# A change to a kernel

A Trainium2 kernel in Tile. Each change is traced through the code before it is run; then its result is given, and at the end why.

## The inputs

From the reference program:

~~~python
D_MODEL = 1024
BATCH = 1
SEQ = 1024
DEPTH = 1
ATT_HEAD_DIM = 64
ATT_HEADS = (D_MODEL // 2) // ATT_HEAD_DIM
ATT_W = ATT_HEADS * ATT_HEAD_DIM
IDX_HEADS = 4
IDX_DIM = 64
TOPK_MAX = 256
Q_BLOCK = 128
HG_KDIM = 128
HG_VDIM = 128
HG_HEADS = (D_MODEL // 2) // HG_VDIM
HG_W = HG_HEADS * HG_VDIM
HG_CHUNK = 64
MIX_W = ATT_W + HG_W
D_FF = 4 * D_MODEL
ROPE_THETA = 10000.0
ALPHA = (2.0 * DEPTH) ** 0.25
BETA = (8.0 * DEPTH) ** -0.25
LN_EPS = 1e-5
RMS_EPS = 1e-6
SPLIT_SIZES = (ATT_W, ATT_W, ATT_W,
               IDX_HEADS * IDX_DIM, IDX_DIM, IDX_HEADS,
               HG_HEADS * HG_KDIM, HG_HEADS * HG_KDIM,
               HG_W, HG_W)
N_IN_COLS = sum(SPLIT_SIZES)
kernel_name = "hymba_dsa_hgrn2_deepnorm"
_drawn_inputs = setup_inputs
def setup_inputs(seed: int = 0) -> dict:
    key = jax.random.key(seed)
    ks = jax.random.split(key, 12)
    f32 = jnp.float32
    x = jax.random.normal(ks[0], (BATCH, SEQ, D_MODEL), f32)
    w_in = jax.random.normal(ks[1], (DEPTH, D_MODEL, N_IN_COLS), f32) * D_MODEL ** -0.5
    w_o = jax.random.normal(ks[2], (DEPTH, MIX_W, D_MODEL), f32) * (MIX_W ** -0.5 * BETA)
    lb_logits = jax.random.normal(ks[3], (DEPTH + 1, HG_HEADS, HG_KDIM), f32) * 0.5
    hg_norm_g = 1.0 + 0.02 * jax.random.normal(ks[4], (DEPTH, HG_HEADS, HG_VDIM), f32)
    ln1_g = 1.0 + 0.02 * jax.random.normal(ks[5], (DEPTH, D_MODEL), f32)
    ln1_b = 0.02 * jax.random.normal(ks[6], (DEPTH, D_MODEL), f32)
    w_up = jax.random.normal(ks[7], (DEPTH, D_MODEL, D_FF), f32) * D_MODEL ** -0.5
    w_down = jax.random.normal(ks[8], (DEPTH, D_FF, D_MODEL), f32) * (D_FF ** -0.5 * BETA)
    ln2_g = 1.0 + 0.02 * jax.random.normal(ks[9], (DEPTH, D_MODEL), f32)
    ln2_b = 0.02 * jax.random.normal(ks[10], (DEPTH, D_MODEL), f32)
    return {"x": x, "w_in": w_in, "w_o": w_o, "lb_logits": lb_logits, "hg_norm_g": hg_norm_g,
            "ln1_g": ln1_g, "ln1_b": ln1_b, "w_up": w_up, "w_down": w_down,
            "ln2_g": ln2_g, "ln2_b": ln2_b}
def setup_inputs(seed=0):
    import zlib
    import numpy as np
    out = dict(_drawn_inputs(seed))
    spreads = {}
    factors = {}
    for name, (base, spread) in spreads.items():
        noise = np.random.default_rng([zlib.crc32(name.encode()), seed]).standard_normal(out[name].shape)
        drawn = base * np.exp(spread * noise) if base else spread * noise
        out[name] = __import__('jax').numpy.asarray(drawn.astype(out[name].dtype))
    for name, factor in factors.items():
        out[name] = (out[name] * factor).astype(out[name].dtype)
    return out
~~~

## The kernel

This version passes the check below.

~~~python
from contextlib import ExitStack
import concourse.bass as bass
import concourse.tile as tile
from concourse import mybir
from concourse._compat import with_exitstack
F32 = mybir.dt.float32
F32R = mybir.dt.float32r
I32 = mybir.dt.int32
U8 = mybir.dt.uint8
I8 = mybir.dt.int8
F16 = mybir.dt.float16
AF = mybir.ActivationFunctionType
OP = mybir.AluOpType
AX = mybir.AxisListType
PSUM = bass.MemoryType.PSUM
DRAM = bass.MemoryType.DRAM
S = 1024
DM = 1024
P = 128
NT = S // P
NK = DM // P
H = 8
HD = 64
IH = 4
GH = 4
DFF = 4096
TOPK = 256
ALPHA = 2.0 ** 0.25
LN_EPS = 1e-5
RMS_EPS = 1e-6
NEG = -1.0e30
OUTCAST = -1.0e38
HUGE = 3.0e38
CQ, CK, CV, CI, CHQ, CHF, CHI, CHG = 0, 512, 1024, 1536, 1860, 2372, 2884, 3396
NI = 324
TC = {"schedule_with_timeline_sim": True}
@with_exitstack
def layer(ctx, tc, x, w_in, w_o, lb_logits, hg_norm_g, ln1_g, ln1_b, w_up, w_down, ln2_g, ln2_b,
          rope_tab, turn_tab, ident_c, causal_c, level_c, block_c, out, probe=None):
    nc = tc.nc
    PE, ACT, DVE, POOL = nc.tensor, nc.scalar, nc.vector, nc.gpsimd
    def dma(dst, src):
        return nc.sync.dma_start(dst, src)
    def rows(ap, c0, c1, k0, nk):
        return ap[k0 * P:(k0 + nk) * P, c0:c1].rearrange("(a p) n -> p a n", p=P)
    def spread(ap, n):
        return bass.AP(tensor=ap.tensor, offset=ap.offset, ap=[[0, P], [1, n]])
    w_in, w_o, w_up, w_down, x = w_in[0], w_o[0], w_up[0], w_down[0], x[0]
    out = out[0]
    base = ctx.enter_context(tc.tile_pool(name="base", bufs=1))
    psum = ctx.enter_context(tc.tile_pool(name="psum", bufs=1, space=PSUM))
    dram = ctx.enter_context(tc.tile_pool(name="dram", bufs=1, space=DRAM))
    def bank(tag, bufs, shape=(P, 512), name="ps"):
        return psum.tile(list(shape), F32, name=name, tag=tag, bufs=bufs)
    def mm_bank(shape=(P, 512)):
        return bank("mm", 4, shape)
    def tr_bank(shape=(P, 4, P)):
        return bank("tr", 2, shape)
    def ou_bank(shape=(P, 512)):
        return bank("ou", 2, shape)
    ident = base.tile([P, P], F32, name="ident")
    dma(ident, ident_c)
    def xt_tile():
        return base.tile([P, 4, NK, P], F32R, name="xt", tag="xt", bufs=4)
    def split_out(hi, lo, src, eng=None):
        first = ACT.activation(hi, src, AF.Copy)
        (eng or DVE).tensor_tensor(lo, src, hi.bitcast(F32), op=OP.subtract)
        return first
    def behind(a, b):
        tc.add_manual_dep(a.ins, b.ins.name, mybir.DependencyInfo(
            mybir.DependencyClass.Sync, mybir.DependencyReason.DATA), reason="order of the work")
    lo_count = [0]
    def weight(srcs, shape, pool_every=2, after=None, halves=False, pool=None):
        raw = (pool or base).tile([P] + shape, F32, name="wraw", tag="wraw", bufs=4 if pool else 2)
        off = 0
        for s in srcs:
            n = s.shape[-1]
            if len(shape) == 2:
                dma(raw[:, :, off:off + n], s)
            else:
                dma(raw[:, off:off + n], s)
            off += n
        w = base.tile([P, 2] + shape, F32R, name="w", tag="w", bufs=5)
        lo_count[0] += 1
        eng = POOL if pool_every and lo_count[0] % pool_every == 0 else DVE
        if halves:
            for a in range(shape[0]):
                hi, lo = [w[:, i, a].rearrange("p (x h d) -> p x h d", x=2, d=32) for i in range(2)]
                split_out(hi, lo, raw[:, a].rearrange("p (h x d) -> p x h d", x=2, d=32), eng)
            return w
        hi = split_out(w[:, 0], w[:, 1], raw, eng)
        if after is not None:
            behind(hi, after)
        return w
    def mm3(ps, ah, al, bh, bl, first, last):
        PE.matmul(ps, ah, bh, start=first, stop=False)
        PE.matmul(ps, ah, bl, start=False, stop=False)
        PE.matmul(ps, al, bh, start=False, stop=last)
    XH = [xt_tile(), xt_tile()]
    XL = [xt_tile(), xt_tile()]
    es_s = ctx.enter_context(ExitStack())
    s_pool = es_s.enter_context(tc.tile_pool(name="s_pool", bufs=1, reuse_waits="tile"))
    score = [s_pool.tile([P, P * (3 + j)], F32, name=f"score{j}") for j in range(6)]
    causal = s_pool.tile([P, 2 * P], F32, name="causal")
    es_t = ctx.enter_context(ExitStack())
    tk = es_t.enter_context(tc.tile_pool(name="tk", bufs=1, reuse_waits="tile"))
    es_a0 = ctx.enter_context(ExitStack())
    a0 = es_a0.enter_context(tc.tile_pool(name="a0", bufs=1, reuse_waits="tile"))
    cs = a0.tile([P, NT, 3, 32], F32, name="cs")
    es_x = ctx.enter_context(ExitStack())
    xp = es_x.enter_context(tc.tile_pool(name="xp", bufs=1, reuse_waits="tile", side="right"))
    es_k = ctx.enter_context(ExitStack())
    def turn_x(t):
        xn = xp.tile([P, DM], F32, name="xn", bufs=5)
        dma(xn, x[t * P:(t + 1) * P, :])
        for g in range(2):
            ps = tr_bank()
            for i in range(4):
                PE.transpose(ps[:, i], xn[:, (4 * g + i) * P:(4 * g + i + 1) * P], ident)
            split_out(XH[t // 4][:, t % 4, 4 * g:4 * g + 4, :], XL[t // 4][:, t % 4, 4 * g:4 * g + 4, :], ps)
    def in_weights(segs, pool_every=1, pool=None):
        n = sum(b - a for a, b in segs)
        return [weight([rows(w_in, a, b, 2 * kp, 2) for a, b in segs], [2, n], pool_every, pool=pool) for kp in range(4)]
    def natural(segs, evac, ws=None):
        n = sum(b - a for a, b in segs)
        ws = ws or in_weights(segs)
        for pr in range(4):
            ps = [mm_bank((P, n)) for _ in range(2)]
            for k in range(NK):
                w = ws[k // 2]
                for i in range(2):
                    t = 2 * pr + i
                    mm3(ps[i], XH[t // 4][:, t % 4, k, :], XL[t // 4][:, t % 4, k, :],
                        w[:, 0, k % 2, :], w[:, 1, k % 2, :], k == 0, k == NK - 1)
            for i in range(2):
                evac(2 * pr + i, ps[i])
            yield
    def turned(c0, dst):
        ws = [weight([rows(w_in, c0, c0 + 512, 2 * kp, 2)], [2, 512], 1, halves=True) for kp in range(4)]
        for g in range(2):
            for i in range(2):
                ps = [mm_bank() for _ in range(2)]
                for k in range(NK):
                    w = ws[k // 2]
                    for b in range(2):
                        sl = slice((2 * b + g) * P, (2 * b + g + 1) * P)
                        mm3(ps[b].rearrange("p (t n) -> p t n", t=4), w[:, 0, k % 2, sl], w[:, 1, k % 2, sl],
                            XH[i][:, :, k, :], XL[i][:, :, k, :], k == 0, k == NK - 1)
                n = slice(i * 512, (i + 1) * 512)
                for b in range(2):
                    u = kq.tile([P, 512], F32, name="ru", bufs=2)
                    v = kq.tile([P, 512], F32, name="rv", bufs=2)
                    DVE.tensor_tensor(u, ps[b], tab[:, 0, n], op=OP.mult)
                    DVE.tensor_tensor(v, ps[1 - b], tab[:, 1, n], op=OP.mult)
                    POOL.tensor_tensor(u, u, v, op=OP.add if b else OP.subtract)
                    parts = kq.tile([P, 2, 512], F32R, name="rparts", bufs=2)
                    split_out(parts[:, 0], parts[:, 1], u)
                    for j in range(2):
                        dma(dst[j, 4 * g:4 * g + 4, b, :, n], parts[:, j].bitcast(F32))
                yield
    def transposed(segs, evac):
        ws = [weight([rows(w_in, a, b, 2 * kp, 2) for a, b in segs], [2, 512], 1) for kp in range(4)]
        for c in range(4):
            ps = [mm_bank() for _ in range(2)]
            for k in range(NK):
                w = ws[k // 2]
                sl = slice(c * P, (c + 1) * P)
                for i in range(2):
                    mm3(ps[i].rearrange("p (t n) -> p t n", t=4), w[:, 0, k % 2, sl], w[:, 1, k % 2, sl],
                        XH[i][:, :, k, :], XL[i][:, :, k, :], k == 0, k == NK - 1)
            for i in range(2):
                evac(c, i, ps[i])
            yield
    first, irs = [], {}
    iqs = ikh = ikl = iw = None
    def idx_evac(t, ps):
        nonlocal iqs, ikh, ikl, iw
        pv = ps[:, :320].rearrange("p (h b d) -> p h b d", h=5, b=2)
        t1 = a0.tile([P, 5, 2, 32], F32, name="rope1", bufs=2)
        t2 = a0.tile([P, 5, 2, 32], F32, name="rope2", bufs=2)
        DVE.tensor_tensor(t1, pv, cs[:, t, 0:1, :].unsqueeze(1).to_broadcast([P, 5, 2, 32]), op=OP.mult)
        for b in range(2):
            DVE.tensor_tensor(t2[:, :, b, :], pv[:, :, 1 - b, :], cs[:, t, 1 + b:2 + b, :].to_broadcast([P, 5, 32]),
                              op=OP.mult)
        if t == 0:
            iqs = a0.tile([P, IH, 768], F32R, name="iqs")
            ikh = a0.tile([P, S], F32R, name="ikh")
            ikl = a0.tile([P, S], F32R, name="ikl")
            iw = a0.tile([P, NT, IH], F32, name="iw")
        rr = a0.tile([P, 5, 2, HD], F32, name="ir", bufs=4)
        for i, eng in enumerate((DVE, POOL)):
            eng.tensor_tensor(rr[:, :, i].rearrange("p h (b d) -> p h b d", b=2), t1, t2, op=OP.add)
        rr = rr.rearrange("p h i d -> p h (i d)")
        first.append(ACT.activation(iw[:, t, :], ps[:, 320:324], AF.Copy, scale=0.0625))
        irs[t] = rr
    def turn_idx(t):
        rr, sl = irs.pop(t), slice(t * P, (t + 1) * P)
        tp = tr_bank((P, P))
        PE.transpose(tp, rr[:, 4], ident)
        split_out(ikh[:, sl], ikl[:, sl], tp)
        if t >= 2:
            sq = slice((t - 2) * P, (t - 1) * P)
            tp = tr_bank()
            for h in range(IH):
                PE.transpose(tp[:, h], rr[:, h], ident)
            ACT.activation(iqs[:, :, sq], tp, AF.Copy)
            DVE.tensor_tensor(iqs[64:, :, sq], tp[64:], iqs[64:, :, sq].bitcast(F32), op=OP.subtract)
    turn_x(0)
    turn_x(1)
    ws = in_weights([(CI, CI + NI)], 2, xp)
    dma(cs, rope_tab)
    ig = natural([(CI, CI + NI)], idx_evac, ws)
    for pr in range(4):
        if pr < 3:
            turn_x(2 * pr + 2)
            turn_x(2 * pr + 3)
        next(ig)
        if pr:
            turn_idx(2 * pr - 2)
            turn_idx(2 * pr - 1)
    es_x.close()
    kq = es_k.enter_context(tc.tile_pool(name="kq", bufs=1, reuse_waits="tile", side="right"))
    tab = kq.tile([P, 2, S], F32, name="tab")
    behind(dma(tab, turn_tab), first[5])
    behind(dma(causal, causal_c), first[7])
    def logits():
        turn_idx(6)
        turn_idx(7)
        for j in range(6):
            t = j + 2
            W = P * (t + 1)
            for h in range(IH):
                for c0 in range(0, W, 512):
                    n = min(512, W - c0)
                    ps = ou_bank()
                    PE.matmul(ps[:, :n], iqs[:, h, j * P:(j + 1) * P], ikh[:, c0:c0 + n], start=True, stop=False)
                    PE.matmul(ps[:, :n], iqs[:, h, j * P:(j + 1) * P], ikl[:, c0:c0 + n], start=False, stop=True)
                    sl = slice(c0, c0 + n)
                    r = kq.tile([P, 512], F32, name="relu", bufs=2)
                    ACT.activation(r[:, :n], ps[:, :n], AF.Relu)
                    if h == 0:
                        DVE.tensor_scalar(score[j][:, sl], r[:, :n], iw[:, t, h:h + 1], None, op0=OP.mult)
                    else:
                        DVE.scalar_tensor_tensor(score[j][:, sl], r[:, :n], iw[:, t, h:h + 1], score[j][:, sl],
                                                 op0=OP.mult, op1=OP.add)
                yield
            POOL.affine_select(score[j][:, t * P:], score[j][:, t * P:], pattern=[[-1, P]], compare_op=OP.is_ge,
                               fill=OUTCAST, base=0, channel_multiplier=1)
    qd = dram.tile([2, H, 2, 32, S], F32, name="qd")
    kd = dram.tile([2, H, 2, 32, S], F32, name="kd")
    vd = dram.tile([S, 512], F32, name="vd")
    NB = 4
    junk = tk.tile([P, S], U8, name="junk")
    equal = tk.tile([P, S], F16, name="equal")
    pos = tk.tile([P, S], F16, name="pos")
    thr = tk.tile([P, 6], F32, name="thr")
    rest = tk.tile([P, 6], F32, name="rest")
    wide = [P * (3 + j) for j in range(6)]
    def reach(j, at, op, res):
        DVE.tensor_scalar(junk[:, :wide[j]], score[j], at, 0.0, op0=op, op1=OP.add, accum_out=res)
    def topk_counts():
        cnt = tk.tile([P, NB], F32, name="cnt")
        cand = tk.tile([P, NB], I32, name="cand")
        acc = tk.tile([P, NB], I32, name="acc")
        cur = thr[:, :NB].bitcast(I32)
        for j in range(NB):
            reach(j, 0.0, OP.is_ge, cnt[:, j:j + 1])
        DVE.tensor_scalar(cur, cnt, float(TOPK), -1.0, op0=OP.is_lt, op1=OP.mult)
        yield
        for b in range(30, -1, -1):
            DVE.tensor_scalar(cand, cur, 1 << b, None, op0=OP.bitwise_xor)
            for j in range(NB):
                reach(j, cand[:, j:j + 1].bitcast(F32), OP.is_ge, cnt[:, j:j + 1])
            DVE.tensor_scalar(acc, cnt, float(TOPK), None, op0=OP.is_ge)
            DVE.copy_predicated(cur, acc, cand)
            yield
    def topk_signs():
        n = 6 - NB
        sjunk = tk.tile([P, S], I8, name="sjunk")
        cnt = tk.tile([P, n], F32, name="scnt")
        cand = tk.tile([P, n], I32, name="scand")
        cur = tk.tile([P, n], I32, name="scur")
        acc = tk.tile([P, n], I32, name="sacc")
        need = tk.tile([P, n], F32, name="need")
        for j in range(n):
            DVE.memset(need[:, j:j + 1], float(2 * TOPK - wide[NB + j]))
        def signs(bias):
            for j in range(n):
                ACT.activation(sjunk[:, :wide[NB + j]], score[NB + j], AF.Sign,
                               bias=0.0 if bias is None else bias[:, j:j + 1], scale=1.0,
                               accum_out=cnt[:, j:j + 1])
        signs(None)
        DVE.tensor_tensor(cnt, cnt, need, op=OP.is_lt)
        DVE.tensor_scalar(cur, cnt, -1.0, None, op0=OP.mult)
        DVE.tensor_scalar(cur, cur, -(1 << 31), None, op0=OP.bitwise_xor)
        yield
        for b in range(30, -1, -1):
            DVE.tensor_scalar(cand, cur, 1 << b, None, op0=OP.bitwise_xor)
            signs(cand.bitcast(F32))
            DVE.tensor_tensor(acc, cnt, need, op=OP.is_ge)
            DVE.copy_predicated(cur, acc, cand)
            yield
        t = thr[:, NB:]
        DVE.tensor_scalar(t.bitcast(I32), cur, -(1 << 31), None, op0=OP.bitwise_xor)
        least = tk.tile([P, n], F32, name="least")
        for j in range(n):
            w = wide[NB + j]
            reach(NB + j, t[:, j:j + 1], OP.is_gt, cnt[:, j:j + 1])
            for c in range(0, w, 512):
                hide = tk.tile([P, 512], F32, name="hide")[:, :min(512, w - c)]
                sc = score[NB + j][:, c:min(w, c + 512)]
                DVE.tensor_scalar(hide, sc, t[:, j:j + 1], HUGE, op0=OP.is_le, op1=OP.mult)
                DVE.tensor_tensor_reduce(hide, hide, sc, 1.0, least[:, j:j + 1] if c else HUGE, op0=OP.add,
                                         op1=OP.min, accum_out=least[:, j:j + 1])
            yield
        DVE.tensor_scalar(acc, cnt, float(TOPK), None, op0=OP.is_ge)
        DVE.copy_predicated(t, acc, least)
        yield
    def select(js):
        for j in js:
            w = wide[j]
            reach(j, thr[:, j:j + 1], OP.is_gt, rest[:, j:j + 1])
            DVE.tensor_scalar(rest[:, j:j + 1], rest[:, j:j + 1], -1.0, float(TOPK), op0=OP.mult, op1=OP.add)
            DVE.tensor_scalar(equal[:, :w], score[j], thr[:, j:j + 1], None, op0=OP.is_equal)
            DVE.tensor_tensor_scan(pos[:, :w], equal[:, :w], equal[:, :w], 0.0, op0=OP.add, op1=OP.max)
            DVE.scalar_tensor_tensor(equal[:, :w], pos[:, :w], rest[:, j:j + 1], equal[:, :w], op0=OP.is_le,
                                     op1=OP.mult)
            DVE.scalar_tensor_tensor(score[j], score[j], thr[:, j:j + 1], equal[:, :w], op0=OP.is_gt, op1=OP.add)
            DVE.tensor_scalar(score[j], score[j], -1.0, -NEG, op0=OP.add, op1=OP.mult)
            yield
    def topk_a():
        yield from topk_counts()
        yield from select(range(NB))
    def topk_b():
        yield from topk_signs()
        yield from select(range(NB, 6))
    level = block = normg = lbs = oml = None
    def hgrn_consts():
        nonlocal level, block, normg, lbs, oml
        level = a1.tile([P, 5, 32], U8, name="level")
        levelf = a1.tile([P, 5, 32], F32, name="levelf")
        dma(levelf, level_c)
        DVE.tensor_copy(level, levelf)
        block = a1.tile([P, 32], F32, name="block")
        dma(block, block_c)
        normg = a1.tile([P, 512], F32, name="normg")
        dma(normg, spread(hg_norm_g, 512))
        lbs = a1.tile([P, 2, GH], F32, name="lbs")
        oml = a1.tile([P, GH], F32, name="oml")
        raw = a1.tile([8, P], F32, name="lbraw")
        dma(raw, lb_logits.rearrange("r h k -> (r h) k"))
        ps = tr_bank((P, 8))
        PE.transpose(ps, raw, ident[:8, :8])
        e = a1.tile([P, 2, GH], F32, name="lbe")
        m = a1.tile([P, GH], F32, name="lbm")
        ACT.activation(e.rearrange("p r h -> p (r h)"), ps, AF.Copy)
        DVE.tensor_tensor(m, e[:, 0], e[:, 1], op=OP.max)
        DVE.tensor_tensor(e, e, m.unsqueeze(1).to_broadcast([P, 2, GH]), op=OP.subtract)
        ACT.activation(e, e, AF.Exp)
        DVE.tensor_tensor(m, e[:, 0], e[:, 1], op=OP.add)
        DVE.reciprocal(m, m)
        DVE.tensor_tensor(lbs[:, 0], e[:, 0], m, op=OP.mult)
        DVE.tensor_scalar(oml, lbs[:, 0], -1.0, 1.0, op0=OP.mult, op1=OP.add)
    def hi_evac(t, ps):
        ACT.activation(HI[:, t, :], ps, AF.Copy)
    hgp = {}
    def hgrn_evac(pair):
        def evac(c, half, ps):
            h = 2 * pair + c // 2
            if c % 2 == 0:
                q = a1.tile([P, 4, P], F32, name="hgq", bufs=5)
                ACT.activation(q.rearrange("p c n -> p (c n)"), ps, AF.Copy)
                hgp[h, half, "q"] = q
            else:
                f = a1.tile([P, 512], F32, name="hgf", bufs=3)
                ACT.activation(f, ps, AF.Sigmoid)
                POOL.tensor_scalar(f, f, oml[:, h:h + 1], lbs[:, 0, h:h + 1], op0=OP.mult, op1=OP.add)
                hgp[h, half, "f"] = f
        return evac
    state = {}
    def rms_scale(ss, n, eps):
        POOL.tensor_scalar(ss, ss, 1.0 / n, eps, op0=OP.mult, op1=OP.add)
        POOL.tensor_tensor(ss, ss, mhalf[:, :1].to_broadcast(list(ss.shape)), op=OP.pow)
    mhalf = base.tile([P, 1], F32, name="mhalf")
    POOL.memset(mhalf, -0.5)
    def hgrn_unit(h, half):
        hg_bank = tr_bank if h % 2 else ou_bank
        q, f = hgp.pop((h, half, "q")), hgp.pop((h, half, "f"))
        kk = a1.tile([P, 4, P], F32, name="hgk", bufs=4)
        kf = kk.rearrange("p c n -> p (c n)")
        qf = q.rearrange("p c n -> p (c n)")
        tot = a1.tile([P, 512], F32, name="hgt", bufs=4)
        A = hgA[half]
        D = a1.tile([P, 4, 32], F32, name="hgD", bufs=4)
        POOL.tensor_scalar(kf, f, -1.0, 1.0, op0=OP.mult, op1=OP.add)
        hs = slice(h * P, (h + 1) * P)
        T, off = [f], 0
        for li in range(7):
            n = 256 >> li
            t2 = T[-1].rearrange("p (b two) -> p b two", two=2)
            T.append(tot[:, off:off + n])
            POOL.tensor_tensor(T[-1], t2[:, :, 0], t2[:, :, 1], op=OP.mult)
            off += n
        def blocks(m, n, at, by):
            lv = hg_bank((P, 4, n))
            for c in range(4):
                for i in at:
                    PE.matmul(lv[i:i + m, c], kk[:, c, i:i + m], q[:, c, i + by:i + by + n], start=True, stop=True)
            return lv
        lv = blocks(32, 32, range(0, P, 32), 0)
        DVE.tensor_tensor(qf, qf, f, op=OP.mult)
        DVE.tensor_tensor(D, lv, block.unsqueeze(1).to_broadcast([P, 4, 32]), op=OP.mult)
        yield
        for li in range(7):
            m = 1 << li
            nb = 256 // m
            if li < 5:
                lv = blocks(32, 32, range(0, P, 32), 0)
            else:
                lv = blocks(m, m, range(0, P, 2 * m), m)
            t2 = T[li].rearrange("p (b two) -> p b two", two=2)
            qv = qf.rearrange("p (b two m) -> p b two m", two=2, m=m)
            kv = kf.rearrange("p (b two m) -> p b two m", two=2, m=m)
            DVE.tensor_tensor(qv[:, :, 1, :], qv[:, :, 1, :], t2[:, :, 0:1].to_broadcast([P, nb, m]), op=OP.mult)
            DVE.tensor_tensor(kv[:, :, 0, :], kv[:, :, 0, :], t2[:, :, 1:2].to_broadcast([P, nb, m]), op=OP.mult)
            if li < 5:
                DVE.copy_predicated(D, level[:, li:li + 1, :].to_broadcast([P, 4, 32]), lv)
            if li == 4:
                for i in range(0, P, 32):
                    POOL.tensor_copy(A[i:i + 32, :, i:i + 32], D[i:i + 32])
            if li > 4:
                for i in range(0, P, 2 * m):
                    ACT.activation(A[i:i + m, :, i + m:i + 2 * m], lv[i:i + m], AF.Copy)
            yield
        T = T[-1]
        tp = hg_bank((P, 4, P))
        for c in range(4):
            PE.transpose(tp[:, c], kk[:, c], ident)
        kt = a1.tile([P, 4, P], F32, name="hgkt", bufs=1)
        ACT.activation(kt, tp, AF.Copy)
        U = hg_bank((P, 4, P))
        nu = 4 if half == 0 else 3
        for c in range(nu):
            PE.matmul(U[:, c], kt[:, c], HI[:, 4 * half + c, hs], start=True, stop=True)
        st = []
        for c in range(4):
            st.append(state.get(h))
            if c < nu:
                s = a1.tile([P, P], F32, name="hgst", bufs=9)
                if state.get(h) is None:
                    DVE.tensor_copy(s, U[:, c])
                else:
                    DVE.scalar_tensor_tensor(s, state[h], T[:, c:c + 1], U[:, c], op0=OP.mult, op1=OP.add)
                state[h] = s
        yield
        o = hg_bank((P, 4, P))
        for c in range(4):
            PE.matmul(o[:, c], A[:, c], HI[:, 4 * half + c, hs], start=True, stop=st[c] is None)
            if st[c] is not None:
                PE.matmul(o[:, c], q[:, c], st[c], start=False, stop=True)
        ss = a1.tile([P, 4], F32, name="hgss", bufs=4)
        for c in range(4):
            sq = a1.tile([P, P], F32, name="hgsq", bufs=2)
            ACT.activation(sq, o[:, c], AF.Square, accum_out=ss[:, c:c + 1])
        rms_scale(ss, P, RMS_EPS)
        for c in range(4):
            DVE.scalar_tensor_tensor(HI[:, 4 * half + c, hs], o[:, c], ss[:, c:c + 1], normg[:, hs],
                                     op0=OP.mult, op1=OP.mult)
        yield
    def hgrn():
        live = []
        for n in range(25):
            if n % 5 == 0 and n // 5 < GH:
                live.append(zip(hgrn_unit(n // 5, 0), hgrn_unit(n // 5, 1)))
            for u in live:
                next(u, None)
            yield
    def v_evac(t, ps):
        r = a1.tile([P, 512], F32, name="vr", bufs=1)
        ACT.activation(r, ps, AF.Copy)
        dma(vd[t * P:(t + 1) * P, :], r)
    def gates(pair, pool, **kw):
        c0 = CHG + 256 * pair
        ws = [weight([rows(w_in, c0, c0 + 256, 4 * kp, 4)], [4, 256], 1) for kp in range(2)]
        for q in range(4):
            ps = [mm_bank((P, 256)) for _ in range(2)]
            for k in range(NK):
                w = ws[k // 4]
                for i in range(2):
                    t = 2 * q + i
                    mm3(ps[i], XH[t // 4][:, t % 4, k, :], XL[t // 4][:, t % 4, k, :],
                        w[:, 0, k % 4, :], w[:, 1, k % 4, :], k == 0, k == NK - 1)
            for i in range(2):
                hv = HI[:, 2 * q + i, 256 * pair:256 * pair + 256]
                g = pool.tile([P, 256], F32, name="gate", bufs=2, **kw)
                ACT.activation(g, ps[i], AF.Sigmoid)
                DVE.tensor_tensor(g, g, ps[i], op=OP.mult)
                POOL.tensor_tensor(hv, hv, g, op=OP.mult)
            yield
    def hgrn_cols(pair):
        return [(c + h * P, c + (h + 1) * P) for h in (2 * pair, 2 * pair + 1) for c in (CHQ, CHF)]
    groups = {1: lambda: turned(CK, kd), 5: lambda: turned(CQ, qd),
              9: lambda: natural([(CHI, CHI + 512)], hi_evac),
              13: lambda: transposed(hgrn_cols(0), hgrn_evac(0)),
              17: lambda: transposed(hgrn_cols(1), hgrn_evac(1)),
              21: lambda: natural([(CV, CV + 512)], v_evac),
              25: lambda: gates(0, a1)}
    def even(gen, a, b, n):
        return gen, {at: n * (at - a) // (b - a) for at in range(a + 1, b + 1)}, b
    side = [even(logits(), 0, 2, 25), even(topk_a(), 2, 18, 36), even(topk_b(), 2, 22, 38),
            (hgrn(), {15: 4, 16: 5, 17: 9, 18: 10, 19: 14, 20: 15, 21: 21, 22: 25}, 22)]
    done = [0] * len(side)
    for at in range(1, 29):
        if at in groups:
            g = groups[at]()
        if at == 9:
            es_k.close()
            es_a0.close()
            es_h = ctx.enter_context(ExitStack())
            h_pool = es_h.enter_context(tc.tile_pool(name="h_pool", bufs=1, reuse_waits="tile", side="right"))
            HI = h_pool.tile([P, NT, 512], F32, name="HI")
            es_a1 = ctx.enter_context(ExitStack())
            a1 = es_a1.enter_context(tc.tile_pool(name="a1", bufs=1, reuse_waits="tile"))
            hgA = [a1.tile([P, 4, P], F32, name=f"hgA{i}") for i in range(2)]
            for i in range(2):
                POOL.memset(hgA[i], 0.0)
            hgrn_consts()
        next(g, None)
        for i, (gen, upto, end) in enumerate(side):
            while done[i] < upto.get(at, 0):
                next(gen, None)
                done[i] += 1
            if at == end:
                for _ in gen:
                    pass
        if probe and "score" in probe and at == 2:
            for j in range(6):
                dma(probe["score"][j * P:(j + 1) * P, :P * (3 + j)], score[j])
    if probe and "hgo" in probe:
        for t in range(NT):
            dma(probe["hgo"][t * P:(t + 1) * P, :], HI[:, t, :])
    if probe and "bias" in probe:
        for j in range(6):
            dma(probe["bias"][j * P:(j + 1) * P, :P * (3 + j)], score[j])
    g1 = gates(1, base, tag="wraw")
    next(g1)
    es_a1.close()
    es_t.close()
    MH, ML = [None] * 2, [None] * 2
    def turn_hg():
        for t in range(NT):
            if t % 4 == 0:
                MH[t // 4], ML[t // 4] = xt_tile(), xt_tile()
            ps = tr_bank()
            for i in range(4):
                PE.transpose(ps[:, i], HI[:, t, i * P:(i + 1) * P], ident)
            split_out(MH[t // 4][:, t % 4, 4:, :], ML[t // 4][:, t % 4, 4:, :], ps)
            yield
    es_b = ctx.enter_context(ExitStack())
    qp = es_b.enter_context(tc.tile_pool(name="qp", bufs=1, reuse_waits="tile"))
    bp = es_b.enter_context(tc.tile_pool(name="bp", bufs=1, reuse_waits="tile"))
    scale = HD ** -0.5
    PT, LAG, FT = 8, 2, 5
    pairs, probs, parts = {}, {}, {}
    def fetch(hp, after=None):
        qs = qp.tile([P, 2, S], F32R, name="qs", bufs=2)
        for j in range(2):
            dma(qs[j * HD:(j + 1) * HD].bitcast(F32), qd[j, 2 * hp:2 * hp + 2].rearrange("h x d s -> (x d) h s"))
        ks = []
        for hh in range(2):
            ks.append(base.tile([P, 2, S], F32R, name="ks", tag="w", bufs=5))
            for r in range(2):
                d = dma(ks[hh][r * HD:(r + 1) * HD].bitcast(F32), kd[:, 2 * hp + hh].rearrange("j x d s -> (x d) j s"))
                if after is not None:
                    behind(d, after)
        va = bq.tile([P, NT, P], F32, name="va", bufs=2) if hp else bp.tile([P, NT, P], F32, name="va0")
        dma(va, vd[:, hp * P:(hp + 1) * P].rearrange("(t p) n -> p t n", p=P))
        pairs[hp] = {"ks": ks, "qs": qs, "va": va}
    def scores(hp, t):
        ks, qs = pairs[hp]["ks"], pairs[hp]["qs"]
        W = P * (t + 1)
        mask = causal[:, P:] if t == 0 else causal if t == 1 else score[t - 2]
        cuts = 1 if W <= 512 else 2
        n = W // cuts
        if "sums" not in pairs[hp]:
            pairs[hp]["sums"] = bp.tile([P, NT, 2], F32, name="sums", bufs=2)
        sums = pairs[hp]["sums"][:, t]
        mx = bp.tile([P, 2, 2], F32, name="mx", bufs=4)
        nm = bp.tile([P, 2], F32, name="nm", bufs=4)
        pr = [bp.tile([P, S], F32, name="pr", bufs=4) if t > 3 else bp.tile([P, 512], F32, name="prs", bufs=4)
              for _ in range(2)]
        for hh in range(2):
            for ci in range(cuts):
                c = slice(ci * n, (ci + 1) * n)
                ps = mm_bank()
                PE.matmul(ps[:, :n], qs[:, hh, t * P:(t + 1) * P], ks[hh][:, 0, c], start=True, stop=False)
                PE.matmul(ps[:, :n], qs[:, hh, t * P:(t + 1) * P], ks[hh][:, 1, c], start=False, stop=True)
                DVE.tensor_tensor_reduce(pr[hh][:, c], ps[:, :n], mask[:, c], 1.0, mx[:, 0, hh:hh + 1] if ci else -HUGE,
                                         op0=OP.add, op1=OP.max, accum_out=mx[:, ci, hh:hh + 1])
        POOL.tensor_scalar(nm, mx[:, cuts - 1], -scale, None, op0=OP.mult)
        for hh in range(2):
            pairs[hp]["last"] = ACT.activation(pr[hh][:, :W], pr[hh][:, :W], AF.Exp, bias=nm[:, hh:hh + 1],
                                               scale=scale, accum_out=sums[:, hh:hh + 1])
        probs[hp, t] = pr
    def turn(hp, m, c):
        parts[hp, m, c] = []
        for hh in range(2):
            pt = bp.tile([P, 2, 2, P], F32, name="pt", bufs=PT)
            tp = tr_bank((P, 2, 2, P))
            n = 4 if c < m else 3
            for i in range(2):
                for g in range(2 * c, 2 * c + 2 if c < m or i else 2 * c + 1):
                    PE.transpose(tp[:, g % 2, i], probs[hp, 2 * m + i][hh][:, g * P:(g + 1) * P], ident)
            if c < m:
                cp = [(pt.rearrange("p g t n -> p (g t n)"), tp.rearrange("p g t n -> p (g t n)"))]
            else:
                cp = [(pt[:, 0], tp[:, 0]), (pt[:, 1, 1], tp[:, 1, 1])]
            for d, u in cp:
                if hh:
                    ACT.activation(d, u, AF.Copy)
                else:
                    DVE.tensor_copy(d, u)
            parts[hp, m, c].append(pt)
    def gather(n, hp, m, c):
        half, i = divmod(2 * m, 4)
        if c == 0 and i == 0:
            pairs[hp]["o", half] = ou_bank((P, 4, P))
        o, va, pt = pairs[hp]["o", half], pairs[hp]["va"], parts.pop((hp, m, c))
        for g in (0, 1) if c < m else (1, 0):
            for hh in range(2):
                sl = slice(hh * HD, (hh + 1) * HD)
                lhs = va[:, 2 * c + g, sl]
                if m == 0:
                    if g == 1:
                        PE.matmul(o[sl, i], va[:, 0, sl], pt[hh][:, 0, 0], start=True, stop=True)
                    PE.matmul(o[sl, i + 1], lhs, pt[hh][:, g, 1], start=g == 1, stop=g == 0)
                elif c < m or g == 0:
                    PE.matmul(o[sl, i:i + 2], lhs, pt[hh][:, g], start=c == 0 and g == 0, stop=c == m)
                else:
                    PE.matmul(o[sl, i + 1], lhs, pt[hh][:, 1, 1], start=False, stop=False)
        if c == m and i == 2:
            sums = pairs[hp]["sums"][:, 4 * half:4 * half + 4]
            wide = bq.tile([P, 4, 2, HD], F32, name="wide", bufs=2)
            DVE.reciprocal(sums, sums)
            POOL.tensor_copy(wide, sums.unsqueeze(3).to_broadcast([P, 4, 2, HD]))
            late.append((n, hp, half, o, wide))
    late = []
    def normalise(due, hp, half, o, wide):
        ps = tr_bank()
        for i in range(4):
            PE.matmul(ps[:, i], wide[:, i].rearrange("p h d -> p (h d)"), ident, start=True, stop=True)
        r = bq.tile([P, 4, P], F32, name="recip", bufs=2)
        ACT.activation(r, ps, AF.Copy)
        DVE.tensor_tensor(r, o, r, op=OP.mult)
        split_out(MH[half][:, :, hp, :], ML[half][:, :, hp, :], r, POOL)
    units = [(hp, m) for hp in range(H // 2) for m in (0, 2, 1, 3)]
    plan, before = [], []
    for u, (hp, m) in enumerate(units):
        turns = [("turn", hp, m, c) for c in range(m + 1)]
        plan += [("scores", hp, 2 * m)] + before[:len(before) // 2]
        plan += [("scores", hp, 2 * m + 1)] + before[len(before) // 2:]
        before = turns
    plan += before
    turned_ = [p for p in plan if p[0] == "turn"]
    fetch(0)
    hgt = turn_hg()
    next(g1)
    nt = ns = 0
    for n, (kind, hp, *u) in enumerate(plan):
        if kind == "scores":
            scores(hp, *u)
            if ns < 4:
                next(hgt)
                next(hgt)
            if ns < 2:
                next(g1)
            if ns == 4:
                for _ in hgt:
                    pass
                es_h.close()
                bq = es_b.enter_context(tc.tile_pool(name="bq", bufs=1, reuse_waits="tile", side="right"))
            if (ns == 4 or ns > 8 and u[0] == FT) and hp < 3:
                fetch(hp + 1, pairs[hp]["last"])
            ns += 1
        else:
            turn(hp, *u)
            nt += 1
            if nt > LAG:
                gather(nt, *turned_[nt - 1 - LAG][1:])
                if late and late[0][0] + 2 <= nt:
                    normalise(*late.pop(0))
    for p in turned_[nt - LAG:]:
        gather(nt, *p[1:])
    for u in late:
        normalise(*u)
    last = pairs[3]["last"]
    es_b.close()
    es_s.close()
    fp = ctx.enter_context(tc.tile_pool(name="fp", bufs=1, reuse_waits="tile"))
    ACC = fp.tile([P, NT, DM], F32, name="ACC")
    def ln_consts(g, b):
        gt = fp.tile([P, DM], F32, name="lng")
        bt = fp.tile([P, DM], F32, name="lnb")
        dma(gt, spread(g, DM))
        dma(bt, spread(b, DM))
        return gt, bt
    def layer_norm(t, gb, cuts, engs, then=None):
        st = fp.tile([P, 2, 6], F32, name="bst", bufs=2)
        mv = fp.tile([P, 2], F32, name="bmv", bufs=2)
        for i in range(2):
            DVE.bn_stats(st[:, i], ACC[:, t, i * 512:(i + 1) * 512])
        DVE.bn_aggr(mv, st)
        rms_scale(mv[:, 1:2], 1, LN_EPS)
        ranges = [slice(i * DM // cuts, (i + 1) * DM // cuts) for i in range(cuts)]
        for c in ranges:
            DVE.scalar_tensor_tensor(ACC[:, t, c], ACC[:, t, c], mv[:, 0:1], gb[0][:, c], op0=OP.subtract, op1=OP.mult)
        for c, eng in zip(ranges, engs):
            if eng is DVE:
                DVE.scalar_tensor_tensor(ACC[:, t, c], ACC[:, t, c], mv[:, 1:2], gb[1][:, c], op0=OP.mult, op1=OP.add)
            else:
                ACT.mul(ACC[:, t, c], ACC[:, t, c], mv[:, 1:2])
                POOL.tensor_tensor(ACC[:, t, c], ACC[:, t, c], gb[1][:, c], op=OP.add)
            if then:
                then(c)
    ln1 = ln_consts(ln1_g, ln1_b)
    NH, NL = [None] * 2, [None] * 2
    def turn_x1(half, ts):
        if NH[half] is None:
            NH[half], NL[half] = xt_tile(), xt_tile()
        for t in ts:
            for g in range(2):
                ps = tr_bank()
                for i in range(4):
                    PE.transpose(ps[:, i], ACC[:, 4 * half + t, (4 * g + i) * P:(4 * g + i + 1) * P], ident)
                split_out(NH[half][:, t, 4 * g:4 * g + 4, :], NL[half][:, t, 4 * g:4 * g + 4, :], ps)
    for half in range(2):
        cs_ = slice(half * 512, half * 512 + 512)
        ws = [weight([rows(w_o, half * 512, half * 512 + 512, 2 * kp, 2)], [2, 512], 1, after=last) for kp in range(4)]
        for prt in range(4):
            ps = [mm_bank() for _ in range(2)]
            for k in range(NK):
                for i in range(2):
                    t = 2 * prt + i
                    mm3(ps[i], MH[t // 4][:, t % 4, k, :], ML[t // 4][:, t % 4, k, :],
                        ws[k // 2][:, 0, k % 2, :], ws[k // 2][:, 1, k % 2, :], k == 0, k == NK - 1)
            for i in range(2):
                t = 2 * prt + i
                xr = fp.tile([P, 512], F32, name="xr", bufs=3)
                dma(xr, x[t * P:(t + 1) * P, cs_])
                DVE.scalar_tensor_tensor(ACC[:, t, cs_], xr, ALPHA, ps[i], op0=OP.mult, op1=OP.add)
                if half == 1:
                    layer_norm(t, ln1, 1, [POOL])
            if half == 1 and prt in (1, 2):
                turn_x1(0, (2 * prt - 2, 2 * prt - 1))
    if probe and "x1" in probe:
        for t in range(NT):
            dma(probe["x1"][t * P:(t + 1) * P, :], ACC[:, t])
    ln2 = ln_consts(ln2_g, ln2_b)
    ND = DFF // P
    CH = 2
    NC = ND // CH
    wus, wds, hs_ = {}, {}, {}
    def up_weights(c):
        wus[c] = [weight([w_up[:, (c * CH + d) * P:(c * CH + d + 1) * P].rearrange("(a p) n -> p a n", p=P)],
                         [NK, P]) for d in range(CH)]
    def down_weights(c):
        wds[c] = [weight([w_down[(c * CH + d) * P:(c * CH + d + 1) * P, :]], [DM]) for d in range(CH)]
    def up(c, half):
        for d in range(CH):
            ps = ou_bank()
            for k in range(NK):
                mm3(ps.rearrange("p (t n) -> p t n", t=4), wus[c][d][:, 0, k], wus[c][d][:, 1, k],
                    NH[half][:, :, k, :], NL[half][:, :, k, :], k == 0, k == NK - 1)
            r = fp.tile([P, 512], F32, name="r", bufs=2)
            ACT.activation(r, ps, AF.Relu)
            h2 = fp.tile([P, 512], F32, name="h2", bufs=2)
            POOL.tensor_tensor(h2, r, r, op=OP.mult)
            ht = fp.tile([P, 2, 512], F32R, name="ht", bufs=8)
            split_out(ht[:, 0], ht[:, 1], h2)
            hs_[c, half, d] = ht
    def down(cs):
        for t in range(NT):
            for g in range(2):
                gs = slice(g * 512, (g + 1) * 512)
                ts = slice((t % 4) * P, (t % 4 + 1) * P)
                ps = mm_bank()
                cd = [(c, d) for c in cs for d in range(CH)]
                for c, d in cd:
                    ht = hs_[c, t // 4, d]
                    mm3(ps, ht[:, 0, ts], ht[:, 1, ts], wds[c][d][:, 0, gs], wds[c][d][:, 1, gs],
                        (c, d) == cd[0], (c, d) == cd[-1])
                if cs[0] == 0:
                    DVE.scalar_tensor_tensor(ACC[:, t, gs], ACC[:, t, gs], ALPHA, ps, op0=OP.mult, op1=OP.add)
                else:
                    DVE.tensor_tensor(ACC[:, t, gs], ACC[:, t, gs], ps, op=OP.add)
            if cs[-1] == NC - 1:
                layer_norm(t, ln2, *((2, [DVE, POOL]) if t == NT - 1 else (1, [POOL])),
                           lambda c: dma(out[t * P:(t + 1) * P, c], ACC[:, t, c]))
    for c in range(NC):
        up_weights(c)
        down_weights(c)
        for half in range(2):
            up(c, half)
            if c == 0 and half == 0:
                turn_x1(1, range(4))
        if c == NC - 1:
            down([c - 1, c])
        elif c < NC - 2:
            down([c])
_INS = ["x", "w_in", "w_o", "lb_logits", "hg_norm_g", "ln1_g", "ln1_b", "w_up", "w_down", "ln2_g", "ln2_b"]
def _tables():
    import numpy as np
    half = HD // 2
    inv = np.power(np.float32(10000.0), -np.arange(half, dtype=np.float32) / np.float32(half)).astype(np.float32)
    ang = (np.arange(S, dtype=np.float32)[:, None] * inv[None, :]).astype(np.float32)
    cos, sin = np.cos(ang).astype(np.float32), np.sin(ang).astype(np.float32)
    tab = np.stack([cos, -sin, sin], 1).reshape(NT, P, 3, half).transpose(1, 0, 2, 3)
    causal = np.zeros((P, 2 * P), np.float32)
    causal[:, P:] = np.where(np.arange(P)[None, :] <= np.arange(P)[:, None], 0.0, NEG)
    level = np.zeros((P, 5, 32), np.float32)
    s, t = np.arange(P)[:, None] % 32, np.arange(32)[None, :]
    for i in range(5):
        m = 1 << i
        level[:, i] = (s // (2 * m) == t // (2 * m)) & ((s // m) % 2 == 0) & ((t // m) % 2 == 1)
    turn = np.stack([np.tile(cos.T, (4, 1)), np.tile(sin.T, (4, 1))], 1)
    return {"rope_tab": np.ascontiguousarray(tab), "turn_tab": turn, "ident_c": np.eye(P, dtype=np.float32),
            "causal_c": causal, "level_c": level,
            "block_c": (s == t).astype(np.float32)}
def kernel(**inputs):
    import numpy as np
    import concourse.bacc as bacc
    from concourse.bass_utils import run_bass_kernel_spmd
    nc = bacc.Bacc("TRN2", target_bir_lowering=False, num_devices=1)
    arrays, args = {}, []
    for name, a in [(n, inputs[n]) for n in _INS] + list(_tables().items()):
        a = np.ascontiguousarray(a)
        arrays[f"in_{name}_dram"] = a
        args.append(nc.dram_tensor(f"in_{name}_dram", a.shape, mybir.dt.from_np(a.dtype), kind="ExternalInput").ap())
    out = nc.dram_tensor("out_0_dram", (1, S, DM), F32, kind="ExternalOutput").ap()
    with tile.TileContext(nc, **TC) as tc:
        layer(tc, *args, out)
    r = run_bass_kernel_spmd(nc, [arrays], core_ids=[0])
    return r.results[0]["out_0_dram"]
~~~

## The check

Each version is built for the chip and then run in the instruction-level simulator with its race detector on. The run must end, and the outputs must be finite and agree with the reference within bounds. A version can fail by a data race, a semaphore race, a deadlock, NaN or inf, wrong values, a read of memory that it has not written, or a refusal by the build. The simulator fills memory that was never written with NaN and refuses most reads of bytes that still belong to an earlier tile. Tile gives a tile its slot at its first write; tiles of one tag take their slots in the order in which the code first writes them, while other ready work may be reordered; a deadlock over slots is found when the kernel is built.

## Change 1, to the kernel above

~~~diff
--- before.py
+++ after.py
@@ -560,10 +560,11 @@
     qp = es_b.enter_context(tc.tile_pool(name="qp", bufs=1, reuse_waits="tile"))
     bp = es_b.enter_context(tc.tile_pool(name="bp", bufs=1, reuse_waits="tile"))
     scale = HD ** -0.5
-    PT, LAG, FT = 8, 2, 5
+    PB = (6, 2)
+    PT, LAG, FT = 8, 1, 5
     pairs, probs, parts = {}, {}, {}
     def fetch(hp, after=None):
-        qs = qp.tile([P, 2, S], F32R, name="qs", bufs=2)
+        qs = bq.tile([P, 2, S], F32R, name="qs1") if hp % 2 else qp.tile([P, 2, S], F32R, name="qs")
         for j in range(2):
             dma(qs[j * HD:(j + 1) * HD].bitcast(F32), qd[j, 2 * hp:2 * hp + 2].rearrange("h x d s -> (x d) h s"))
         ks = []
@@ -587,7 +588,7 @@
         sums = pairs[hp]["sums"][:, t]
         mx = bp.tile([P, 2, 2], F32, name="mx", bufs=4)
         nm = bp.tile([P, 2], F32, name="nm", bufs=4)
-        pr = [bp.tile([P, S], F32, name="pr", bufs=4) if t > 3 else bp.tile([P, 512], F32, name="prs", bufs=4)
+        pr = [bp.tile([P, S], F32, name="pr", bufs=PB[0]) if t > 3 else bp.tile([P, 512], F32, name="prs", bufs=PB[1])
               for _ in range(2)]
         for hh in range(2):
             for ci in range(cuts):
@@ -640,7 +641,7 @@
                     PE.matmul(o[sl, i + 1], lhs, pt[hh][:, 1, 1], start=False, stop=False)
         if c == m and i == 2:
             sums = pairs[hp]["sums"][:, 4 * half:4 * half + 4]
-            wide = bq.tile([P, 4, 2, HD], F32, name="wide", bufs=2)
+            wide = bq.tile([P, 4, 2, HD], F32, name="wide")
             DVE.reciprocal(sums, sums)
             POOL.tensor_copy(wide, sums.unsqueeze(3).to_broadcast([P, 4, 2, HD]))
             late.append((n, hp, half, o, wide))
@@ -649,7 +650,7 @@
         ps = tr_bank()
         for i in range(4):
             PE.matmul(ps[:, i], wide[:, i].rearrange("p h d -> p (h d)"), ident, start=True, stop=True)
-        r = bq.tile([P, 4, P], F32, name="recip", bufs=2)
+        r = bq.tile([P, 4, P], F32, name="recip")
         ACT.activation(r, ps, AF.Copy)
         DVE.tensor_tensor(r, o, r, op=OP.mult)
         split_out(MH[half][:, :, hp, :], ML[half][:, :, hp, :], r, POOL)
~~~

### Trace

1. The hunks, in order.
 - `PB = (6, 2)` is new, and `LAG` goes from 2 to 1. `PT` stays 8.
 - `qs`: two slots in `qp` become one slot `qs` in `qp` (even hp) and one `qs1` in `bq` (odd hp), 8 KiB each.
 - `pr`: tag "pr" (4 KiB) goes from 4 to 6 slots, and tag "prs" (2 KiB) from 4 to 2.
 - `wide` in `bq`: 2 slots to 1, 2 KiB each.
 - `recip` in `bq`: 2 slots to 1, 2 KiB each.

2. Space. The left side changes by -8 (`qs`), +8 (`pr`) and -4 (`prs`), so -4 KiB. The right side changes by +8 (`qs1`), -2 and -2, so +4 KiB. The sum is unchanged.

3. Is `bq` bound before `qs1` is used? `fetch(0)` takes the `qp` branch. `fetch(1)` runs at `ns == 4`, after `bq = es_b.enter_context(...)` in the same pass. `fetch(2)` at hp 1, t=5 reuses the slot of hp 0, whose score matmuls all precede it in code. `fetch(3)` reuses nothing, or waits for hp 1's `qs1` readers, which also precede it. Both DMAs fill all 128 partitions. Closed.

4. `LAG = 1`. Turns per pair: m=0 has 1, m=2 has 3, m=1 has 2, m=3 has 4. `gather` of turn k follows turn k+1, so about two turns' `pt` tiles are pending (4, briefly), within 8. The `ou` banks: half 0 opens at m=0 and half 1 at m=2. The next pair's half 0 takes the bank released by `normalise` of half 0, four turns earlier in code. Its half 1 opens one gather before the previous half 1's `normalise` in code; that gather can wait while the normalise, whose inputs are already there, goes first, since its `tr` bank follows only turns with free `pt` slots. Nothing blocks here.

5. Single `wide` and `recip`. Half 0 is appended at the gather of (1,1) and half 1 at (3,3), four turns later; `normalise` is issued at `late[0][0] + 2 <= nt`. Each earlier tile's readers precede the next first write, and nothing in them needs the later tile. Closed.

6. `prs` with 2 slots. `for _ in range(2)` makes one tile per hh, so one call of `scores` with t<=3 fills both slots. Take m=0: t=0 holds both. t=1's `tensor_tensor_reduce` needs a slot, so it waits for the last reader of `probs[0,0][hh]`. That reader is in `turn(0,0,0)`: with c=m, i=0, g covers only 0. Can that transpose go before t=1 exists? Yes: hh=0 writes its i=0 part in `tr` bank 0 and hh=1 in `tr` bank 1. Both t=0 tiles are then released, t=1 is written, `nm` and Exp run, and the i=1 transposes complete. With two `tr` banks this just passes, given reordering.

7. m=1, t=2 and t=3, both on tag "prs" since `t > 3` is false. t=2 holds both slots. Readers of `probs[0,2][0]`:
 - `turn(0,1,0)`: c<m, g=0,1, into tp of (c0,hh0).
 - `turn(0,1,1)`: c=m, i=0, g=2, into tp of (c1,hh0).
 The same holds for hh=1. So neither slot is released before a c=1 transpose.

8. Can the c=1 transposes go early, as in step 6? Each `turn` takes `tp = tr_bank((P, 2, 2, P))` per hh, and `tr` has 2 slots, first written in code order: (c0,hh0), (c0,hh1), (c1,hh0), (c1,hh1). (c1,hh0) needs a third, so (c0,hh0) or (c0,hh1) must be released. Their copy for c<m reads all of `tp`, including `tp[:, g, 1]`, written by the transposes of `probs[0, 3][hh]` (i=1).

9. The cycle: t=3's reduce into `pr[hh]` waits for a "prs" slot; that waits for `PE.transpose(tp[:, 0, 0], probs[0, 2][hh][:, 256:384])` in `turn(0,1,1)`; that waits for a "tr" bank; that waits for the copy in `turn(0,1,0)`; that waits for transposes of `probs[0,3]`, which wait for t=3's reduce. Does another order escape? Within a tag, first writes follow code order, and any `tr` tile between or before cannot add a bank. Either c0 tile needs t=3 for its own hh, and even t=3's first tile needs one of the two t=2 slots. No escape. The old 4 slots held t=2 and t=3 together, so the chain never formed.

10. `pr` with 6 slots only grows: t=4,5 take 4 and t=6 two more, then t=7 reuses two of the first four. Those belong to m=2, whose turns are in code before or between the scores of m=1. No new demand.

11. Weighing. Steps 2 to 5 and 10 close. Step 9 is a circular wait over the `prs` and `tr` slots at hp=0, m=1, met on every schedule and before any value is computed, since slot deadlocks are found at build. The forecast is a deadlock reported while the kernel is built.

Verdict before the run: it deadlocks (chance of passing: 4 in 100).

### Result

The version deadlocked.

~~~text
DeadlockException: Deadlock detected!
Tile qs_5522 (needed by I-5523, InstDMACopy from kernel.py::43) is waiting for a slot of tag 'qs' (without tag= or offset=, a tile's tag is its name) of pool 'qp' (bufs=1); all of that tag's slots are held by qs_4839.
Tile wraw_6595 (needed by I-6596, InstDMACopy from kernel.py::43) is waiting for a slot of tag 'wraw' (without tag= or offset=, a tile's tag is its name) of pool 'base' (bufs=2); all of that tag's slots are held by wraw_6585, wraw_6590.
Tile qs1_5896 (needed by I-5897, InstDMACopy from kernel.py::43) is waiting for a slot of tag 'qs1' (without tag= or offset=, a tile's tag is its name) of pool 'bq' (bufs=1); all of that tag's slots are held by qs1_5194.
Tile va_5905 (needed by I-5906, InstDMACopy from kernel.py::43) is waiting for a slot of tag 'va' (without tag= or offset=, a tile's tag is its name) of pool 'bq' (bufs=2); all of that tag's slots are held by va_5203, va_5531.
Tile prs_5228 (needed by I-5233, InstCustomDveAnt from kernel.py::599) is waiting for a slot of tag 'prs' (without tag= or offset=, a tile's tag is its name) of pool 'bp' (bufs=2); all of that tag's slots are held by prs_5177, prs_5178.
Tile ps_5290 (needed by I-5291, InstMatmult from kernel.py::597) is waiting for a slot of tag 'mm' of pool 'psum' (bufs=4); all of that tag's slots are held by ps_5230, ps_5234, ps_5282, ps_5286.
Tile ps_5343 (needed by I-5344, InstMatmult from kernel.py::614) is waiting for a slot of tag 'tr' of pool 'psum' (bufs=2); all of that tag's slots are held by ps_5302, ps_5309.
If the tiles on a line above must be live at the same time, raise bufs= for their tag or give some of them another tag.
  line 841, in kernel: with tile.TileContext(nc, **TC) as tc:
~~~

## Trying a fix

Step 9 found this. `prs_5228` is a tile of t=3; `prs_5177` and `prs_5178` are those of t=2; `ps_5302` and `ps_5309` are the c=0 `tr` banks, `ps_5343` the c=1 one. Four `prs` slots are needed; `PT` can pay their 4 KiB under `LAG = 1`.

~~~diff
--- before.py
+++ after.py
@@ -561,6 +561,6 @@
     bp = es_b.enter_context(tc.tile_pool(name="bp", bufs=1, reuse_waits="tile"))
     scale = HD ** -0.5
-    PB = (6, 2)
-    PT, LAG, FT = 8, 1, 5
+    PB = (6, 4)
+    PT, LAG, FT = 6, 1, 5
     pairs, probs, parts = {}, {}, {}
     def fetch(hp, after=None):
~~~

Four `prs` slots hold t=2 and t=3 together; three would not do, as one `nm` needs both heads' maxima. The slots cost 4 KiB, and two fewer `pt` tiles return 4 KiB, so both sides keep the change's totals. With `LAG = 1`, a blocked gather leaves four `pt` tiles live, so six let the next turns and `normalise` proceed. The remaining risk is a space or slot fault hidden by the first. Chance of passing: 87 in 100.

The patched version passed the check.

The patched version passed, though it was not run on a chip. That shows that four `prs` slots, six `pr` slots and `PT = 6` build together under `LAG = 1` with single `wide` and `recip`. It does not test five or seven `pt` slots, or say how much space was left. The patch cures the fault; it gives up the cut of `prs` and two `pt` slots. The code shows no second place to mend.

## Why change 1 failed

A slot is given at first write, in code order within a tag, as the check's statement says. Tiles whose last readers need a later tile of their own tag must therefore be held together with it. For m=1 that is four `prs` tiles: two query blocks times two heads. The original `bufs=4` held them all.

On a chip. The build stops while the instructions are being ordered, so no program exists and nothing reaches a chip.

The trace in hindsight. The forecast was right. Steps 7 to 9 decided it. The step 6 claim that m=0 passes is consistent, since the stop came at t=3.

False steps, none bearing on the outcome:
- Step 3, "reuses nothing, or waits": only the first alternative is false. `qs1` has one slot, so fetch(3) always reuses it and waits for the readers of hp 1.
- Step 4, "four turns earlier in code": with `nt` at n when half 0 is appended, its `normalise` falls at n+2 and the next pair's half 0 opens at n+5, so three turns.
- Step 10, "before or between the scores of m=1": one m=2 turn lies between, and two follow `scores(0, 3)`.

The failing build left open the later `ou`, `wide` and `recip` reuse with `LAG = 1`. The patched version kept all three and passed, with `PT = 6`.

To carry over. When a change cuts the slots of a tag whose tiles are consumed in pairs across several transposes, count for every unit how many tiles must live until the last reader, and check whether that reader's PSUM tag can be refilled before the second tile of the pair exists; here a unit with one turn fits in two slots and a unit with two turns does not.
